# A change to a kernel

A Trainium2 kernel in raw Bass. Each change is traced through the code before it is run; then its result is given, and at the end why.

## The inputs

From the reference program:

~~~python
D_MODEL = 1024
BATCH = 1
SEQ = 1024
DEPTH = 1
CHUNK = 64
D_MIX = D_MODEL
RET_WIDTH = D_MIX // 2
RET_HEADS = 4
RET_DK = RET_WIDTH // RET_HEADS
RET_DV = RET_WIDTH // RET_HEADS
ROPE_BASE = 10000.0
GLA_WIDTH = D_MIX - RET_WIDTH
GLA_HEADS = 4
GLA_KEY_WIDTH = GLA_WIDTH // 2
GLA_DK = GLA_KEY_WIDTH // GLA_HEADS
GLA_DV = GLA_WIDTH // GLA_HEADS
GLA_GATE_RANK = 16
GLA_GATE_TAU = 16.0
D_FF = 4 * D_MODEL
LN_EPS = 1e-5
DEEPNORM_ALPHA = (2.0 * DEPTH) ** 0.25
DEEPNORM_BETA = (8.0 * DEPTH) ** -0.25
IN_SPLITS = (RET_WIDTH, RET_WIDTH, RET_WIDTH, RET_WIDTH,
             GLA_KEY_WIDTH, GLA_KEY_WIDTH, GLA_WIDTH, GLA_WIDTH, GLA_GATE_RANK)
D_IN_PROJ = sum(IN_SPLITS)
VALUE_SLOTS = (2, 6)
_first_inputs = first_inputs
_narrow_inputs = first_inputs
MEM_LEN = 256
D_MIX_2 = D_MODEL
SSD_WIDTH = D_MIX_2 // 2
SSD_HEAD_DIM = 64
SSD_HEADS = SSD_WIDTH // SSD_HEAD_DIM
SSD_GROUPS = 2
SSD_HEADS_PER_GROUP = SSD_HEADS // SSD_GROUPS
SSD_STATE = 128
SSD_CONV = 4
def setup_inputs(seed=0):
    out = dict(first_inputs(seed))
    for name, value in second_inputs(seed + 1).items():
        if name != "x":
            out[name + "_2"] = value
    return out
def setup_inputs(seed=0):
    import zlib
    import numpy as np
    out = dict(_drawn_inputs(seed))
    spreads = {}
    factors = {}
    for name, (base, spread) in spreads.items():
        noise = np.random.default_rng([zlib.crc32(name.encode()), seed]).standard_normal(out[name].shape)
        drawn = base * np.exp(spread * noise) if base else spread * noise
        out[name] = jnp.asarray(drawn.astype(out[name].dtype))
    for name, factor in factors.items():
        out[name] = (out[name] * factor).astype(out[name].dtype)
    return out
~~~

## The kernel

This version passes the check below. Parts that the changes do not touch are left out, as marked.

~~~python
from contextlib import ExitStack
import numpy as np
import concourse.bass as bass
from concourse import mybir
P = 128
SEQ = 1024
D = 1024
TT = SEQ // P
KT = D // P
HALF = 512
CHUNK = 64
EPS = 1e-5
# ... lines 13 to 18 left out
M_SCALE = 1 / 32
# ... lines 20 to 25 left out
COLS = {}
# ... lines 27 to 62 left out
def program(nc, I, out, block_decay):
    ctx = ExitStack()
    with ctx:
# ... lines 66 to 69 left out
        R = sb("R", [P, TT, D])
        XT = sb("XT", [P, 2, KT, SEQ], F16)
# ... lines 72 to 75 left out
        S = sb("S", [P, 15, 1024])
# ... lines 77 to 79 left out
        MV = sb("MV", [P, 8, 2])
        SD = sb("SD", [P, 3, 8])
        MODC = sb("MODC", [P, 4, 8])
        SM = sb("SM", [P, 88])
        PS = ctx.enter_context(nc.psum_tensor("PS", [P, 8, 512], F32))
        IDENT, LE, GT, ONES = (BASE[:, i, :] for i in range(4))
        TMP = S[:, 13:15, :].rearrange("p a n -> p (a n)").rearrange("p (q n) -> p q n", n=HALF)
        def col(name, i=0, n=1):
            at = COLS[name][0] + i
            return COL[:, at:at + n]
# ... lines 90 to 92 left out
        w_split = sem("w_split")
        w_used = sem("w_used")
        job_done = sem("job_done")
# ... lines 96 to 99 left out
        var_ready = sem("var_ready")
# ... lines 101 to 113 left out
        par_in = {n: sem(f"par_{n}") for n in ("ret", "gla", "ln1", "ln2", "rg", "s5", "iota", "ln1_2", "ln2_2", "ln3_2")}
        rows_ready = sem("rows_ready")
# ... lines 116 to 131 left out
        C = {n: i for i, n in enumerate(names)}
# ... lines 133 to 144 left out
        RU.update({n: unit(R, i) for n, i in dict(qd=0, kn=1, a=2, rs=3, on=4, g1=5).items()})
# ... lines 146 to 148 left out
        GU.update({n: unit(R, i) for n, i in dict(e1=0, e2=1, eb=2, ebl=3, p1=4, p2=5).items()})
        GU.update(v=unit(S, 4, 2), gg=unit(R, 6, 2), on=unit(R, 0, 2), gw=S[:, 11, 512:768],
# ... lines 151 to 161 left out
        def mod_columns(chunk):
            v = {0: 0, 1: 1, 3: 2, 4: 3}[chunk // 2]
            return MODC[:, v, 4 * (chunk % 2):4 * (chunk % 2) + 4], col("b_mod", 8 * v + 4 * (chunk % 2), 4)
# ... lines 165 to 169 left out
        SIDE = {"out": 104, "mlp1": 120}
# ... lines 171 to 187 left out
        XU = XT[:, :, :, :].rearrange("p l k n -> p (l k n)").bitcast(F32).rearrange("p (a n) -> p a n", a=8)
# ... lines 189 to 204 left out
        SSD_TILES = [[2 * g, 2 * g + 1, 4 + g, 6 + g] for g in range(2)]
        MEMT = Hf[:, 0:2048].bitcast(F16).rearrange("p (l k m) -> p l k m", l=2, k=KT)
        VE = [Hf[:, 2048:3072], Hf[:, 6144:7168]]
        KE = Hf[:, 4096:6144].rearrange("p (k m) -> p k m", k=KT)
        KV = nc.dram_tensor("kv_scratch", (P, 4, 1024), F32, kind="Internal").ap()
        KTC = unit(S, 4, 2).rearrange("p (k m) -> p k m", k=KT)
        VR = S[:, 6:8, :]
# ... lines 212 to 217 stand in the diff
        WIDE["s5rg"] = 311
        WIDE["o2a"] = 323
        WIDE["s5"] = 339
        WIDE["o2"] = 343
        WIDE["q"] = 359
        WIDE["wo"] = 375
        WIDE["mlp2"] = 391
# ... lines 225 to 227 left out
        SSD_SIDES = 6 + 31
# ... lines 229 to 237 left out
        def ssd_side(g, t, what):
            at = SIDE["ssd"] + g * SSD_SIDES
            if what == "xn":
                return at + t
            if what == "bn":
                return at + 4 + t
            at += 6
            if what in ("cb", "seg"):
                return at + (0 if t == 0 else 4 * t - 2) + (what == "seg")
            return at + (4 * t + 4 if t < 7 else 30) + (what == "st")
        def att_side(h, what, i):
            at = SIDE["att"] + 12 * h
            return at + {"s": (0, 1, 3, 5), "t": (2, 4, 6, 7), "o": (8, 9, 10, 11)}[what][i]
# ... lines 251 to 264 left out
        ln_rows = sem("ln_rows")
# ... lines 266 to 285 left out
        def _(sp):
            sp.dma_start(BASE[:], I["k_base"].rearrange("p (a n) -> p a n", a=4)).then_inc(consts_in, 16)
            sp.dma_start(COL[:], I["cols"]).then_inc(consts_in, 16)
            sp.dma_start(R[:], I["x"][0].rearrange("(t p) f -> p t f", p=P)).then_inc(x_in, 16)
# ... lines 290 to 296 left out
            for i, at in enumerate((2 * D, 5 * D)):
                sp.dma_start(S[:, (9, 12)[i], :], I["b_ada"][:, at:at + D].to_broadcast([P, D])).then_inc(gate_b_in, 16)
# ... lines 299 to 303 left out
            def wide_chunk(c, pieces):
                width = sum(n for _, _, n in pieces)
                for hf in range(2):
                    dst = WS[:, hf, 0:4 * width].rearrange("p (k n) -> p k n", k=4)
                    at, parts = 0, []
# ... lines 309 to 316 left out
            def mlp_stream(c0, w1, w2):
                wide_chunk(c0, [(w1, 0, HALF)])
                with sp.Fori(0, NF - 1) as j:
                    for hf in range(2):
                        sp.wait_ge(w_stage_free, 2 * (c0 + 1) + hf + 1 + 4 * j)
# ... lines 322 to 324 left out
                    for hf in range(2):
                        sp.wait_ge(w_stage_free, 2 * (c0 + 2) + hf + 1 + 4 * j)
# ... lines 327 to 363 left out
        def _(pool):
            pool.sem_inc(w_stage_free, 2)
            def split(slot, hi_done):
                for hf in range(2):
                    pool.wait_ge(w_hi, hi_done + hf)
                    pool.tensor_tensor(WB[:, slot, 1, hf * 2048:(hf + 1) * 2048], WS[:, hf, :],
                                       WB[:, slot, 0, hf * 2048:(hf + 1) * 2048],
                                       ALU.subtract).then_inc(w_stage_free, 1)
                pool.drain().then_inc(w_split, 1)
            def split_narrow(c, width):
                n = 4 * width
                for hf in range(2):
                    pool.wait_ge(w_hi, 2 * c + 1 + hf)
                    pool.tensor_tensor(WB[:, c % 2, 1, hf * n:(hf + 1) * n], WS[:, hf, 0:n],
                                       WB[:, c % 2, 0, hf * n:(hf + 1) * n],
                                       ALU.subtract).then_inc(w_stage_free, 1)
                pool.drain().then_inc(w_split, 1)
            def s5_share():
                B = SB5
                def whole_turns(j):
                    pool.wait_ge(s5_ph, j + 1)
                    pool.tensor_tensor(B["ph"][j], B["ph"][j], B["turns"][j], ALU.subtract).then_inc(s5_turns, 1)
# ... lines 386 to 417 left out
            def residual(tail, first, rows_at):
                pool.wait_ge(ln_rows, tail + 1)
# ... lines 420 to 453 left out
            pool.wait_ge(par_in["ln3_2"], 32)
            for t in range(TT):
                pool.wait_ge(rows_ready, 8 * 6 + t + 1)
# ... lines 457 to 461 left out
        def _(pe):
# ... lines 463 to 478 left out
            def gemm(o, lhs, rhs, n, first=True, last=True):
                for k in range(n):
                    (ah, al), (bh, bl) = lhs(k), rhs(k)
                    pe.matmul(o, ah, bh, start=(first and k == 0), stop=False, skip_group_check=True)
                    pe.matmul(o, ah, bl, start=False, stop=False, skip_group_check=True)
                    mm = pe.matmul(o, al, bh, start=False, stop=(last and k == n - 1), skip_group_check=True)
                return mm
            def hilo(t, k, a, b):
                return t[:, 0, k, a:b], t[:, 1, k, a:b]
            def chunk_used():
                pe.drain().then_inc(w_used, 1)
            def early_rows(c, A, t, ready=None):
                if t == 0:
                    pe.wait_ge(w_split, c + 1)
# ... lines 493 to 512 left out
            for n in range(4):
                b = wide_bank()
                pe.wait_ge(ada_acc, n + 1)
                mod_matmuls(b, [S[:, 7 + n // 2, (n % 2) * HALF:(n % 2 + 1) * HALF]]).then_inc(job_done, 1)
                J[0] += 1
            def late_job(i):
# ... lines 519 to 527 left out
                mm.then_inc(job_done, 1)
                J[0] += 1
            pe.wait_ge(rows_ready, 8)
# ... lines 531 to 536 left out
            pe.wait_ge(w_split, C["glr"] + 1)
            W = wide(C["glr"], 16)
            for hf in range(2):
                b = wide_bank()
                gemm(PS[0:16, b, :], lambda k: hilo(W, k, 0, 16), lambda k: hilo(XT, k, hf * HALF, (hf + 1) * HALF),
                     KT).then_inc(job_done, 1)
                J[0] += 1
            chunk_used()
            def project_job(W, j):
# ... lines 546 to 555 left out
                mm.then_inc(job_done, 1)
                J[0] += 1
            RU = ret_units
            def gate_job(pr, j):
                W = wide(C[f"gg{pr}"], 256)
# ... lines 561 to 565 left out
                mm.then_inc(job_done, 1)
                J[0] += 1
            for h in range(-1, 4):
                if h < 3:
                    pe.wait_ge(w_split, C[f"ret{h + 1}"] + 1)
                    W = wide(C[f"ret{h + 1}"])
                else:
                    pe.wait_ge(w_split, C["gg0"] + 1)
                for j in range(8):
# ... lines 575 to 628 left out
                    if j == 7:
                        if h < 3:
                            chunk_used()
                        if h == 3:
                            pe.wait_ge(w_split, C["gla0"] + 1)
# ... lines 634 to 647 left out
            for pr in range(2):
                pe.wait_ge(w_split, C[f"gla{pr}"] + 1)
                W = wide(C[f"gla{pr}"])
                pe.wait_ge(par_in["gla"], 32)
# ... lines 652 to 672 left out
                for j in range(TT):
                    b = side_bank()
                    hh, r = j % 2, slice(64 * (j % 2), 64 * (j % 2) + 64)
                    for u in range(2):
                        t = 2 * (j // 2) + u
                        for f, (ks, qs) in enumerate((("e2", "p1"), ("e1", "p2"))):
                            at = (2 * u + f) * P
                            mm = pe.matmul(PS[:, b, at:at + P], GU[ks][r, t * P:(t + 1) * P],
# ... lines 681 to 701 left out
                for g in range(4):
# ... lines 703 to 707 left out
                    for u in range(4):
                        t = 4 * (g % 2) + u
                        for hh in (g // 2,):
                            at = u * P
                            for f in range(2):
                                mm = pe.matmul(PS[:, b, at:at + P], GU["a"][:, hh, t, f, :],
                                               v3[:, t, hh * P:(hh + 1) * P], start=(f == 0), stop=False,
                                               skip_group_check=True)
                            for cc in range(2):
# ... lines 717 to 720 left out
                                mm = pe.matmul(PS[64 * cc:64 * cc + 64, b, at:at + P],
# ... lines 722 to 725 left out
                if pr == 0:
                    pe.wait_ge(w_split, C["gg1"] + 1)
                    for j in range(4):
                        gate_job(1, j)
                    chunk_used()
# ... lines 731 to 737 left out
            def rows_gemm(A, ks, t, cols, W):
                b = wide_bank()
                mm = gemm(PS[:, b, 0:cols[1] - cols[0]], lambda k: hilo(A, ks[k], t * P, (t + 1) * P),
                          lambda k: hilo(W, ks[k], *cols), len(ks))
                mm.then_inc(job_done, 1)
                J[0] += 1
            def transpose_half(hf, src):
# ... lines 745 to 764 stand in the diff
                need = rr[0]
                def later():
                    pe.wait_ge(rows_ready, need)
                    transpose_half(1, src)
                rest[0] = later
            rr = [8]
            rest = [None]
# ... lines 772 to 774 left out
            def mlp(c0, src, last):
                def hidden_job(W, j, par, extra):
                    hf, f = j // 4, j % 4
                    b = wide_bank(extra=extra)
                    gemm(PS[:, b, :], lambda k: hilo(W, k, f * P, (f + 1) * P),
                         lambda k: hilo(XT, k, hf * HALF, (hf + 1) * HALF), KT).then_inc(job_done, 1)
                    J[0] += 1
                def down_job(W, j, par, extra):
                    t, n = j // 2, j % 2
                    b = wide_bank(extra=extra)
                    gemm(PS[:, b, :], lambda k: (H[:, 0, 4 * par + k, t * P:(t + 1) * P],
                                                 H[:, 1, 4 * par + k, t * P:(t + 1) * P]),
                         lambda k: hilo(W, k, n * HALF, (n + 1) * HALF), 4).then_inc(job_done, 1)
                    J[0] += 1
                q0 = pieces
                pe.wait_ge(w_split, c0 + 1)
                for j in range(8):
# ... lines 792 to 795 left out
                    hidden_job(wide(c0), j, 0, 0)
                chunk_used()
                def pair(u, extra2, extra):
                    c = c0 + 1 + 2 * u
                    pe.wait_ge(w_split, c + 1 + extra2)
                    for j in range(8):
                        hidden_job(wide(c), j, (u + 1) % 2, extra)
                    chunk_used()
                    pe.wait_ge(w_split, c + 2 + extra2)
# ... lines 805 to 807 left out
                    chunk_used()
# ... lines 809 to 813 left out
                pe.wait_ge(w_split, c0 + 2 * NF)
                pe.wait_ge(piece_done, q0 + 8 * NF)
                for j in range(16):
                    down_job(deep(c0 + 2 * NF - 1), j, 1, 0)
                    if j == 10 and not last:
                        pe.wait_ge(rows_ready, rr[0] + 4)
                        transpose_half(0, src)
                chunk_used()
                if not last:
                    second_half(src)
            mlp(C["mlp1"], lambda t: R[:, t, :], False)
            pieces += 8 * NF + 16
            pe.wait_ge(piece_done, pieces - 8)
            pe.wait_ge(w_split, C["z"] + 1)
            W = wide(C["z"])
            for t in range(4):
                rows_gemm(XT, range(KT), t, (0, HALF), W)
            rest[0]()
            pe.wait_ge(piece_done, pieces)
            for t in range(4, 8):
                rows_gemm(XT, range(KT), t, (0, HALF), W)
            chunk_used()
# ... lines 836 to 843 left out
            def columns_job(W, f, hf):
                b = wide_bank()
                gemm(PS[:, b, :], lambda k: hilo(W, k, f * P, (f + 1) * P),
                     lambda k: hilo(XT, k, hf * HALF, (hf + 1) * HALF), KT).then_inc(job_done, 1)
                J[0] += 1
            def key_job(i):
# ... lines 850 to 852 left out
                if q == 0:
                    pe.wait_ge(w_split, C[f"wk{n}"] + 1)
                W = wide(C[f"wk{n}"])
# ... lines 856 to 860 left out
                mm.then_inc(job_done, 1)
# ... lines 862 to 864 left out
            def value_job(i):
                n, m = i // 2, i % 2
                if m == 0:
                    pe.wait_ge(w_split, C[f"wv{n}"] + 1)
                W = wide(C[f"wv{n}"])
                b = wide_bank()
                gemm(PS[:, b, :], lambda k: hilo(MEMT, k, m * P, (m + 1) * P),
                     lambda k: hilo(W, k, 0, HALF), KT).then_inc(job_done, 1)
# ... lines 873 to 876 left out
            for g in range(2):
                pe.wait_ge(w_split, C[f"ssd{g}"] + 1)
                W = wide(C[f"ssd{g}"])
                for j in range(8):
                    if g == 0 and j == 4:
                        pe.wait_ge(w_split, C["dt"] + 1)
# ... lines 883 to 886 left out
                        mm.then_inc(job_done, 1)
# ... lines 888 to 942 left out
            pe.wait_ge(w_split, C["s5rg"] + 1)
            W = wide(C["s5rg"])
            for j in range(4):
                columns_job(W, j // 2, j % 2)
            pe.wait_ge(rows_ready, rr[0] + 8)
# ... lines 948 to 957 left out
            pe.wait_ge(w_split, C["rgg"] + 1)
            W = wide(C["rgg"], 256)
# ... lines 960 to 962 left out
            pe.wait_ge(par_in["rg"], 32)
# ... lines 964 to 973 left out
            for n in range(2):
                pe.wait_ge(w_split, C[f"o2_{n}"] + 1)
# ... lines 976 to 978 left out
            pe.wait_ge(par_in["s5"], 32)
            bw = XU[:, 0:2, :].rearrange("p a n -> p (a n)").rearrange("p (i j n) -> p i j n", i=2, j=8)
            cw = XU[:, 2:4, :].rearrange("p a n -> p (a n)").rearrange("p (i j n) -> p i j n", i=2, j=8)
            for j in range(9):
# ... lines 983 to 988 left out
                if j >= 1:
# ... lines 990 to 996 left out
                    for hf in range(2):
# ... lines 998 to 1002 left out
                        if jj % 4 == 3:
                            mm.then_inc(job_done, 1)
# ... lines 1005 to 1027 left out
            pe.wait_ge(w_split, C["wq0"] + 1)
# ... lines 1029 to 1034 left out
            def between(h, q):
# ... lines 1036 to 1040 left out
                elif h < 3:
                    if h == 1 and q == 0:
                        pe.wait_ge(w_split, C["wq1"] + 1)
# ... lines 1044 to 1092 left out
        def _(act):
# ... lines 1094 to 1097 left out
            def wide_in():
                j = J[0]
                J[0] += 1
                act.wait_ge(job_done, j + 1)
                return j % 4
# ... lines 1103 to 1113 left out
            def to_pieces(bank, hi, func, scale=1.0, bias=0.0):
                to_tmp(PS[:, bank, :], func, scale, bias).then_inc(tmp_full, 1)
                act.activation(hi, PS[:, bank, :], func, scale=scale, bias=bias).then_inc(evac[bank], 1)
            def half_of(t, k, hf):
                return t[:, 0, k, hf * HALF:(hf + 1) * HALF]
            def root(n):
                NS[0] += 1
                act.wait_ge(var_ready, NS[0])
                act.activation(SD[:, 1, 0:n], SD[:, 0, 0:n], ACT.Sqrt).then_inc(sd_ready, 1)
            def root_at(t):
                NS[0] += 1
                act.wait_ge(var_ready, NS[0])
                act.activation(SD[:, 1, t:t + 1], SD[:, 0, t:t + 1], ACT.Sqrt).then_inc(sd_ready, 1)
            NT = [0]
            def normalise(dst, t):
                NT[0] += 1
                act.wait_ge(norm_ready, NT[0])
                act.activation(dst, R[:, t, :], ACT.Identity, scale=SD[:, 2, t:t + 1],
                               bias=SM[:, 40 + t:41 + t]).then_inc(rows_ready, 1)
# ... lines 1133 to 1140 left out
            def round_chunk(c):
                for hf in range(2):
                    round_half(c % 2, hf, 4 * narrow.get(c, HALF), loaded_at[c], c + 1)
            act.wait_ge(consts_in, 32)
            act.activation(SM[:, 0:8], col("c", 0, 8), ACT.Silu).then_inc(silu_c, 1)
# ... lines 1146 to 1150 left out
            def load_late(i):
                act.wait_ge(*((job_done, LATE_JOBS[i - 1] + 1) if i else (ada_free, 8)))
# ... lines 1153 to 1158 left out
            act.dma_start(S[:, 11, :].rearrange("p (a h n) -> p a h n", a=2, h=4), I["k_ret"]).then_inc(par_in["ret"], 16)
            act.dma_start(S[:, 5:7, :], I["k_rope"]).then_inc(par_in["ret"], 16)
# ... lines 1161 to 1180 left out
            for h in range(-1, 4):
                nxt = h < 3
                if nxt:
                    if h >= 0:
                        act.wait_ge(mix_v, mv_ret(h, "rot"))
                    for j in range(4):
                        b = wide_in()
                        if j == 1 and h >= 0:
                            for g in range(2):
# ... lines 1190 to 1193 left out
                                act.activation(RU["kn"][:, g * HALF:(g + 1) * HALF], PS[:, bb, :], ACT.Copy,
                                               scale=col("k_decay", h)).then_inc(evac[bb], 1)
# ... lines 1196 to 1198 left out
                else:
                    for g in range(2):
# ... lines 1201 to 1204 left out
                        act.activation(RU["kn"][:, g * HALF:(g + 1) * HALF], PS[:, bb, :], ACT.Copy,
                                       scale=col("k_decay", h)).then_inc(evac[bb], 1)
# ... lines 1207 to 1211 left out
                for j in range(4):
                    if nxt:
# ... lines 1214 to 1218 left out
                        src = PS[:, b, :].rearrange("p (t n) -> p t n", t=2)
                        act.activation(RU["v"][:, j * 256:(j + 1) * 256].rearrange("p (t n) -> p t n", t=2),
                                       src[:, :, 0:P], ACT.Copy, scale=UNSCALE)
                        act.activation(RU[f"g{(h + 1) % 2}"][:, j * 256:(j + 1) * 256].rearrange(
                            "p (t n) -> p t n", t=2), src[:, :, P:256], ACT.Silu, scale=UNSCALE).then_inc(evac[b], 1)
                    if j == 1 and h >= 0:
                        root(8)
                if nxt:
                    round_chunk(C[("ret2", "ret3", "gg0", "gla0")[h + 1]])
                if h >= 0:
                    for g in range(2):
                        K[0] = ret_side(h, "mt", g)
                        bb = side_in()
                        to_pieces(bb, half_of(H, h, g), ACT.Copy, col("ret_norm", h))
            barrier(2)
            act.dma_start(S[:, 11, 0:512].rearrange("p (a b n) -> p a b n", a=2, b=2),
                          I["k_gla"]).then_inc(par_in["gla"], 16)
            act.dma_start(S[0:16, 11, 512:768], I["gla_gate_w"][0]).then_inc(par_in["gla"], 16)
            GU = gla_units
            v3 = GU["v"].rearrange("p (t n) -> p t n", t=TT)
            for pr in range(2):
# ... lines 1240 to 1243 left out
                def queries_keys():
                    for j in range(4):
                        b = wide_in()
# ... lines 1247 to 1252 left out
                for hf in range(2):
                    b = side_in()
                    z = GU["e1"][:, hf * HALF:(hf + 1) * HALF]
                    act.activation(z, PS[:, b, :], ACT.Identity, bias=col("gate_b", pr)).then_inc(evac[b], 1)
# ... lines 1257 to 1261 left out
                act.activation(GU["e2"], GU["e2"], ACT.Ln, bias=1.0).then_inc(mix_a, 1)
# ... lines 1263 to 1267 left out
                for j in range(4):
                    b = wide_in()
# ... lines 1270 to 1274 left out
                round_chunk(C[("gla1", "out1")[pr]])
# ... lines 1276 to 1289 left out
                if pr == 0:
                    round_chunk(C["out0"])
                K[0] = k0 + 20
                for hh in range(2):
                    for hf in range(2):
                        b = side_in()
                        to_pieces(b, half_of(H, 4 + 2 * pr + hh, hf), ACT.Copy, col("gla_norm", 2 * pr + hh))
            barrier(3)
            def columns_half(hf, scale, bias):
                for k in range(KT):
                    b = side_in()
                    to_pieces(b, half_of(XT, k, hf), ACT.Identity, scale(k), bias(k))
# ... lines 1302 to 1314 stand in the diff
            K[0] = SIDE["out"]
            act.dma_start(R[:], I["x"][0].rearrange("(t p) f -> p t f", p=P)).then_inc(x_in, 16)
            load_rows("ln1", I["ln1_w"], I["ln1_b"])
            J[0] += 16
            norm_tail(2, lambda k: MODC[:, 3, k:k + 1], lambda k: MODC[:, 2, k:k + 1], C["mlp1"])
            def mlp(c0, name, lnw, lnb, last):
                def hidden(extra_j, extra_q):
                    for _ in range(8):
                        j = J[0]
                        J[0] += 1
                        act.wait_ge(job_done, j + 1 + extra_j)
# ... lines 1326 to 1333 left out
                with act.Fori(0, 3) as i:
                    for u in range(2):
                        round_next(c0 + 2 + 2 * u, i)
                        hidden(48 * i, 16 * i)
                        J[0] += 16
                        round_next(c0 + 3 + 2 * u, i)
                J[0] += 96
                Q[0] += 32
                round_next(c0 + 14)
                hidden(0, 0)
                round_next(c0 + 15)
# ... lines 1345 to 1347 left out
                load_rows(name, lnw, lnb, 0 if last else 8)
                if last:
                    for t in range(TT):
                        root_at(t)
                        normalise(R[:, t, :], t)
                    for t in range(TT):
                        act.wait_ge(res_ready, 24 + t + 1)
                        act.dma_start(out[0].rearrange("(t p) f -> p t f", p=P)[:, t, :],
# ... lines 1356 to 1362 stand in the diff
            act.wait_ge(job_done, WIDE["z"])
            for m in range(2):
                act.dma_start(VE[m], I["mem_2"][0].rearrange("(m p) f -> p m f", p=P)[:, m, :]).then_inc(mem_in, 16)
            J[0] = WIDE["z"]
            for t in range(TT):
                b = wide_in()
                act.activation(YZ[:, t, :], PS[:, b, :], ACT.Silu, scale=UNSCALE).then_inc(evac[b], 1)
            round_chunk(C["dt"])
# ... lines 1371 to 1373 left out
            act.activation(AROW, col("a_log", 0, 8), ACT.Exp)
            J[0] = ssd_wide(0, 0)
            for g in range(2):
                for f in range(4):
# ... lines 1378 to 1380 left out
                    for hf in range(2):
                        b = wide_in()
# ... lines 1383 to 1393 left out
                round_chunk(C[("wk0", "wv1")[g]])
# ... lines 1395 to 1410 left out
                if g == 0:
                    round_chunk(C["wk1"])
                for t in range(TT):
# ... lines 1414 to 1418 left out
                    if t % 2:
                        b = wide_in()
# ... lines 1421 to 1424 left out
                    if t == 3:
                        round_chunk(C[("ssd1", "s5rg")[g]])
                    if t == 7:
                        round_chunk(C[("wv0", "rgg")[g]])
# ... lines 1429 to 1438 left out
            for hf in range(2):
                for k in range(4):
                    b = side_in()
                    to_pieces(b, half_of(H, k, hf), ACT.Copy, col("ssd_norm", k))
            barrier(4)
            act.dma_start(SB5["iota"], I["k_iota"]).then_inc(par_in["iota"], 16)
            act.dma_start(S[:, 12, 0:512].rearrange("p (i f n) -> p i f n", i=2, f=2), I["rg_w"]).then_inc(par_in["rg"], 16)
            act.dma_start(S[:, 12, 512:1024].rearrange("p (k e) -> p k e", k=2),
                          I["s5_glu_w_2"][0].rearrange("(k p) e -> p k e", p=P)).then_inc(par_in["rg"], 16)
# ... lines 1448 to 1460 left out
            act.dma_start(XU[:, 0:2, :].rearrange("p a n -> p (a n)"),
                          I["s5_b"].rearrange("p i j n -> p (i j n)")).then_inc(par_in["s5"], 16)
            act.dma_start(XU[:, 2:4, :].rearrange("p a n -> p (a n)"),
                          I["s5_c"].rearrange("p i j n -> p (i j n)")).then_inc(par_in["s5"], 16)
# ... lines 1465 to 1468 left out
            act.activation(q(0), col("log_step", 0, 8), ACT.Exp).then_inc(s5_a, 1)
            K[0] = SIDE["rg"]
            for i in range(2):
                for f in range(2):
                    for hf in range(2):
                        b = side_in()
                        act.activation(S[:, (2, 8)[i] + f, hf * HALF:(hf + 1) * HALF], PS[:, b, :], ACT.Sigmoid,
                                       bias=col(("rg_ba", "rg_bx")[i], f)).then_inc(evac[b], 1)
# ... lines 1477 to 1484 left out
            act.activation(q(6), q(6), ACT.Sin, scale=-TWO_PI, bias=HALF_PI).then_inc(s5_a, 1)
# ... lines 1486 to 1515 left out
            act.wait_ge(par_in["iota"], 16)
# ... lines 1517 to 1531 left out
            for f in range(2):
                for hf in range(2):
                    b = side_in()
                    act.activation(S[:, 10 + f, hf * HALF:(hf + 1) * HALF], PS[:, b, :], ACT.Sigmoid,
                                   bias=col("s5_glu_b", f)).then_inc(evac[b], 1)
# ... lines 1537 to 1552 left out
            for n in range(2):
                for hh in range(2):
# ... lines 1555 to 1560 left out
                    for q in range(4):
# ... lines 1562 to 1569 left out
                        for u in range(2):
                            act.activation(PR[q % 2][:, u * MEM:(u + 1) * MEM], PS[:, b, u * MEM:(u + 1) * MEM],
                                           ACT.Exp, bias=SM[:, m + 2 + u:m + 3 + u],
# ... lines 1573 to 1581 left out
                        if h == 0 and q == 1:
                            round_chunk(C["wo0"])
                        if h == 2 and q == 3:
                            round_chunk(C["wo1"])
# ... lines 1586 to 1594 left out
            norm_tail(1, lambda k: col("ln2_g_2", k), lambda k: col("ln2_b_2", k), C["mlp2"])
            mlp(C["mlp2"], "ln3_2", I["ln3_g_2"], I["ln3_b_2"], True)
        @block.vector
        def _(dve):
# ... lines 1599 to 1602 left out
            def wide_in():
                j = J[0]
                J[0] += 1
                dve.wait_ge(job_done, j + 1)
                return j % 4
# ... lines 1608 to 1612 left out
            def split_piece(bank, hi, lo, extra=0):
# ... lines 1614 to 1618 left out
                dve.tensor_tensor(lo, TMP[:, q % 4, :], hi, ALU.subtract).then_inc(piece_done, 1)
            def rest_piece(k, hi, lo):
                q = Q[0]
                Q[0] += 1
                dve.wait_ge(tmp_full, q + 1)
                need_side(dve, k)
                dve.tensor_tensor(lo, TMP[:, q % 4, :], hi, ALU.subtract).then_inc(piece_done, 1)
            def barrier(n):
                dve.drain().then_inc(phase_end, 1)
# ... lines 1628 to 1634 stand in the diff
                dve.drain()
            def stats(src, t, width):
                n = width // min(width, HALF)
                for s in range(n):
                    w = width // n
                    dve.bn_stats(ST[:, t, 6 * s:6 * s + 6], src[:, s * w:(s + 1) * w])
                dve.drain()
                dve.bn_aggr(MV[:, t, :], ST[:, t, 0:6 * n])
            dve.wait_ge(x_in, 16)
            for t in range(TT):
                stats(R[:, t, :], t, D)
            dve.drain()
            dve.tensor_copy(SD[:, 0, :], MV[:, :, 1])
            dve.drain()
            inv_root(8, EPS)
            for t in range(TT):
                dve.tensor_scalar(R[:, t, :], R[:, t, :], MV[:, t, 0:1], SD[:, 2, t:t + 1],
                                  ALU.subtract, ALU.mult).then_inc(rows_ready, 1)
            dve.wait_ge(silu_c, 1)
            dve.wait_ge(consts_in, 32)
            for name in ("ret_norm", "gla_norm", "ssd_norm"):
                dve.tensor_scalar(col(name, 0, 4), col(name, 0, 4), M_SCALE, None, ALU.mult)
            dve.tensor_scalar(col("ln2_w", 0, 48), col("ln2_w", 0, 48), X_SCALE, None, ALU.mult)
            for v in (1, 3):
                dve.tensor_scalar(col("b_mod", 8 * v, 8), col("b_mod", 8 * v, 8), 1.0, None, ALU.add)
            dve.drain()
            dve.tensor_scalar(col("b_mod", 0, 32), col("b_mod", 0, 32), X_SCALE, None, ALU.mult)
            def mod_evac(chunk):
                b = wide_in()
                dst, bias = mod_columns(chunk)
                return dve.scalar_tensor_tensor(dst, PS[:, b, 0:4], X_SCALE, bias, ALU.mult,
                                                ALU.add).then_inc(evac[b], 1)
            for n in range(4):
                acc = S[:, 7 + n // 2, (n % 2) * HALF:(n % 2 + 1) * HALF]
                for hf in range(2):
                    q = 2 * n + hf
                    dve.wait_ge(ada_in[q % 4], 16 * (q // 4 + 1))
                    for j in range(4):
# ... lines 1673 to 1676 left out
                        else:
                            dve.drain()
                            last = dve.scalar_tensor_tensor(acc, w, s, acc, ALU.mult, ALU.add)
# ... lines 1680 to 1687 left out
            def late_evac(i):
                J[0] = LATE_JOBS[i]
                if i in GATE_ROWS:
                    dve.wait_ge(gate_b_in, 32)
                    unit_, hf = GATE_ROWS[i]
                    b = wide_in()
# ... lines 1694 to 1697 left out
            def columns_half(hf, dst):
                for k in range(KT):
                    K[0] += 1
                    rest_piece(K[0] - 1, dst[:, 0, k, hf * HALF:(hf + 1) * HALF], dst[:, 1, k, hf * HALF:(hf + 1) * HALF])
            for hf in range(2):
                columns_half(hf, XT)
            barrier(1)
            def head_norm(n_heads, src, dst, gate, center):
                for i in range(n_heads):
                    dve.bn_stats(ST[:, i, 0:6], src(i))
                dve.drain()
                for i in range(n_heads):
                    dve.bn_aggr(MV[:, i, :], ST[:, i, 0:6])
                dve.drain()
                if center:
                    dve.tensor_copy(SD[:, 0, 0:n_heads], MV[:, 0:n_heads, 1])
# ... lines 1714 to 1727 left out
            dve.wait_ge(par_in["ret"], 32)
# ... lines 1729 to 1746 left out
            for h in range(4):
# ... lines 1748 to 1758 left out
                for g in range(2):
                    K[0] = ret_side(h, "u", g)
                    b = side_in()
                    for u in range(4):
                        n = 4 * g + u
                        src = PS[:, b, u * P:(u + 1) * P]
# ... lines 1765 to 1769 left out
                        else:
                            dve.drain()
                            last = dve.scalar_tensor_tensor(nxt, RU["rs"][:, n * P:(n + 1) * P], block_decay[h],
# ... lines 1773 to 1780 left out
                src = lambda i: PS[:, (b0, b1)[i // 4], (i % 4) * P:(i % 4 + 1) * P]
# ... lines 1782 to 1793 left out
            dve.wait_ge(par_in["gla"], 32)
            chunks = lambda x: x.rearrange("p (c n) -> p c n", n=CHUNK)
            for pr in range(2):
                k0 = gla_side(pr)
                dve.wait_ge(mix_a, ma_gla(pr, 0))
                dve.scalar_tensor_tensor(GU["e1"], GU["e1"], 0.0, GU["e2"], ALU.min, ALU.subtract)
# ... lines 1800 to 1806 left out
                dve.tensor_tensor(chunks(GU["bm"]), b3, b3[:, :, 31:32].to_broadcast([P, 16, CHUNK]), ALU.subtract)
                dve.tensor_tensor(chunks(GU["ebl"]), b3[:, :, 63:64].to_broadcast([P, 16, CHUNK]), b3, ALU.subtract)
# ... lines 1809 to 1835 left out
                for g in range(2):
                    banks = (side_in(), side_in())
                    for u in range(8):
                        c = 8 * g + u
                        b = banks[u % 2]
                        src = PS[:, b, (u // 2) * P:(u // 2 + 1) * P]
                        if c == 15:
                            break
                        if c == 0:
                            last = dve.tensor_copy(GU["st"][:, 1, :], src)
                        else:
                            dve.drain()
                            last = dve.scalar_tensor_tensor(GU["st"][:, c + 1, :], GU["st"][:, c, :],
                                                            SM[:, 16 + c:17 + c], src, ALU.mult, ALU.add)
# ... lines 1850 to 1852 left out
                for i in range(2):
                    b0 = side_in()
                    b1 = side_in()
                    src = lambda x: PS[:, (b0, b1)[x // 4], (x % 4) * P:(x % 4 + 1) * P]
                    head_norm(8, src, lambda x: GU["on"][:, x * 256 + i * P:x * 256 + (i + 1) * P], None, False)
# ... lines 1858 to 1867 left out
            def scale_rows(at=0):
                for i in range(at, at + 2):
                    dve.tensor_scalar(S[:, i, :], S[:, i, :], ALPHA, None, ALU.mult)
                return dve.drain()
            def hand_over(t):
                dve.scalar_tensor_tensor(SM[:, 40 + t:41 + t], MV[:, t, 0:1], -1.0, SD[:, 2, t:t + 1],
                                         ALU.mult, ALU.mult)
                dve.drain().then_inc(norm_ready, 1)
# ... lines 1876 to 1891 stand in the diff
                if gate is None:
                    dve.scalar_tensor_tensor(r, PS[:, b, :], 1 / (W_SCALE * scale), r, ALU.mult,
                                             ALU.add).then_inc(evac[b], 1)
                    return
                dve.scalar_tensor_tensor(tmp, PS[:, b, :], 1 / (W_SCALE * scale), S[:, gate, n * HALF:(n + 1) * HALF],
                                         ALU.mult, ALU.mult).then_inc(evac[b], 1)
                dve.drain()
                if first:
                    dve.scalar_tensor_tensor(r, r, ALPHA, tmp, ALU.mult, ALU.add)
                else:
                    dve.tensor_tensor(r, r, tmp, ALU.add)
            def norm_twice(t):
                norm_rows(t, EPS, plain=False)
# ... lines 1905 to 1931 stand in the diff
                        hf, f = j // 4, j % 4
                        bank = J[0] % 4
                        J[0] += 1
                        split_piece(bank, H[:, 0, 4 * par_ + f, hf * HALF:(hf + 1) * HALF],
                                    H[:, 1, 4 * par_ + f, hf * HALF:(hf + 1) * HALF], extra_q)
                def down(extra_j, tail):
                    for j in range(16):
# ... lines 1939 to 1941 left out
                        dve.wait_ge(job_done, jj + 1 + extra_j)
                        gated_add(jj % 4, j // 2, j % 2, gate, False, F_SCALE)
                        if tail and j % 2 == 1:
                            dve.drain()
                            norm_rows(j // 2, EPS)
                            if j == 7 and not last:
                                columns_half(0, XT)
# ... lines 1949 to 1959 left out
                if not last:
                    dve.wait_ge(par_in[par], 32)
                    scale_rows(8).then_inc(ln_rows, 1)
                down(0, True)
                if not last:
                    columns_half(1, XT)
# ... lines 1966 to 1988 left out
            def step_sizes():
                J[0] = WIDE["dt"]
                b = wide_in()
                dve.scalar_tensor_tensor(DT, PS[:, b, 0:64].rearrange("p (t h) -> p t h", t=TT), UNSCALE,
                                         col("dt_bias", 0, 8).rearrange("p (a h) -> p a h", a=1).to_broadcast([P, TT, 8]),
# ... lines 1994 to 2003 left out
            def convolve(dst, raw, weight, bias, signal=None):
                dve.drain()
                dve.tensor_scalar(dst, raw, weight(3), bias, ALU.mult, ALU.add)
# ... lines 2007 to 2098 left out
            for t in range(TT):
                dve.tensor_scalar(YZ[:, t, :], YZ[:, t, :], SD[:, 2, t:t + 1], None, ALU.mult).then_inc(rows_ready, 1)
# ... lines 2101 to 2184 left out
            dve.tensor_scalar(H[:, 0, 6:8, :], S[:, 2:4, :], M_SCALE, None, ALU.mult)
            dve.drain()
            dve.scalar_tensor_tensor(H[:, 1, 6:8, :], S[:, 2:4, :], M_SCALE, H[:, 0, 6:8, :], ALU.mult,
                                     ALU.subtract)
            dve.drain().then_inc(rg_v, 1)
            early_out(4)
            dve.wait_ge(par_in["s5"], 32)
# ... lines 2192 to 2195 left out
            for j in range(8):
# ... lines 2197 to 2210 left out
                dve.tensor_tensor(gre, gre, mv, ALU.subtract)
# ... lines 2212 to 2224 left out
                dve.tensor_tensor(hre, hre, mv, ALU.subtract)
                dve.drain().then_inc(s5_v, 1)
            J[0] = WIDE["s5"]
            for f in range(2):
                for hf in range(2):
                    b = wide_in()
                    c = slice(hf * HALF, (hf + 1) * HALF)
                    dve.scalar_tensor_tensor(S[:, 8 + f, c], S[:, f, c], col("s5_d", f), PS[:, b, :],
# ... lines 2233 to 2237 left out
            dve.drain()
            dve.wait_ge(s5_im, 8)
            dve.tensor_scalar(H[:, 0, 4:6, :], S[:, 8:10, :], M_SCALE, None, ALU.mult)
            dve.drain()
            dve.scalar_tensor_tensor(H[:, 1, 4:6, :], S[:, 8:10, :], M_SCALE, H[:, 0, 4:6, :], ALU.mult,
                                     ALU.subtract)
            barrier(5)
# ... lines 2245 to 2264 stand in the diff
            for h in range(4):
                def maxima(q):
                    K[0] = att_side(h, "s", q)
                    b = side_in()
                    m = 64 + 16 * (q % 2)
                    dve.tensor_reduce(SM[:, m:m + 2], PS[:, b, :].rearrange("p (u m) -> p u m", u=2), AX.X, ALU.max)
                    dve.drain()
# ... lines 2272 to 2291 left out
def packed(x):
# ... lines 2293 to 2311 left out
    for n in ("ln2_w", "ln2_b", "ln1_g_2", "ln1_b_2", "ln2_g_2", "ln2_b_2"):
# ... lines 2313 to 2316 left out
    for name, (at, n) in COLS.items():
        out[:, at:at + n] = parts[name]
# ... lines 2319 to 2334 left out
_SENT = ["x", "w_ada", "b_ada", "w_in", "gla_gate_w", "w_out", "ln1_w", "ln1_b", "w_ff1", "w_ff2", "ln2_w", "ln2_b",
# ... lines 2336 to 2355 left out
~~~

## The check

Each version is built for the chip and then run in the instruction-level simulator with its race detector on. The run must end, and the outputs must be finite and agree with the reference within bounds. A version can fail by a data race, a semaphore race, a deadlock, NaN or inf, wrong values, a read of memory that it has not written, or a refusal by the build. The simulator fills memory that was never written with NaN and refuses most reads of bytes that still belong to an earlier tile.

## Change 1, to the kernel above

~~~diff
--- before.py
+++ after.py
@@ -212,6 +212,7 @@
         QC = [S[:, 8 + i, :] for i in range(4)]
         PTC = S[:, 2:4, :]
         PR = [S[:, 12, i * HALF:(i + 1) * HALF] for i in range(2)]
+        OUT_ORDER = [(n, t) for first in (0, 4) for n in range(2) for t in range(first, first + 4)]
         WIDE["z"] = 278
         WIDE["dt"] = 290
         WIDE["ssd"] = 287
@@ -745,20 +746,21 @@
                 for k in range(KT):
                     transpose_rows(src, 4 * hf, k)
             def out_projection(c0, A, src, ks=range(KT), started=False):
-                for n in range(2):
-                    pe.wait_ge(w_split, c0 + n + 1)
+                for n, t in OUT_ORDER:
+                    if t in (0, 4):
+                        pe.wait_ge(w_split, c0 + n + 1)
                     W = wide(c0 + n)
-                    for t in range(TT):
-                        if started and n == 0 and t < 4:
-                            gemm(PS[:, J[0] % 4, :], lambda k: hilo(A, 6 + k, t * P, (t + 1) * P),
-                                 lambda k: hilo(W, 6 + k, 0, HALF), 2, first=False).then_inc(job_done, 1)
-                            J[0] += 1
-                        else:
-                            rows_gemm(A, ks, t, (0, HALF), W)
-                        if n == 1 and t == 5:
-                            pe.wait_ge(rows_ready, rr[0] + 4)
-                            transpose_half(0, src)
-                    chunk_used()
+                    if started and n == 0 and t < 4:
+                        gemm(PS[:, J[0] % 4, :], lambda k: hilo(A, 6 + k, t * P, (t + 1) * P),
+                             lambda k: hilo(W, 6 + k, 0, HALF), 2, first=False).then_inc(job_done, 1)
+                        J[0] += 1
+                    else:
+                        rows_gemm(A, ks, t, (0, HALF), W)
+                    if t == 7:
+                        chunk_used()
+                    if (n, t) == (1, 5):
+                        pe.wait_ge(rows_ready, rr[0] + 4)
+                        transpose_half(0, src)
                 second_half(src)
             def second_half(src):
                 rr[0] += 8
@@ -1302,13 +1304,16 @@
             def load_rows(name, w, bias, at=0):
                 act.dma_start(S[:, at, :], w.to_broadcast([P, D])).then_inc(par_in[name], 16)
                 act.dma_start(S[:, at + 1, :], bias.to_broadcast([P, D])).then_inc(par_in[name], 16)
-            def norm_tail(roots, scale, bias, first):
-                round_chunk(first)
+            def norm_tail(roots, scale, bias, first, early=False):
+                if early:
+                    round_chunk(first)
                 for t in range(TT):
                     for _ in range(roots):
                         root_at(t)
                     normalise(S[:, 2 + t % 4, :] if roots == 2 else R[:, t, :], t)
                     if t == 3:
+                        if not early:
+                            round_chunk(first)
                         columns_half(0, scale, bias)
                 round_chunk(first + 1)
                 columns_half(1, scale, bias)
@@ -1356,7 +1361,7 @@
                                       R[:, t, :]).then_inc(stored, 16)
                     act.wait_ge(stored, 16 * TT)
                 else:
-                    norm_tail(1, lambda k: col("ln2_w", k), lambda k: col("ln2_b", k), C["z"])
+                    norm_tail(1, lambda k: col("ln2_w", k), lambda k: col("ln2_b", k), C["z"], early=True)
             K[0] = SIDE["mlp1"]
             J[0] = 86
             mlp(C["mlp1"], "ln2", I["ln2_w"], I["ln2_b"], False)
@@ -1628,7 +1633,8 @@
                 dve.wait_ge(phase_end, N_ENGINES * n)
             def inv_root(n, eps, at=None):
                 c = slice(0, n) if at is None else slice(at, at + 1)
-                dve.tensor_scalar(SD[:, 0, c], SD[:, 0, c], eps, None, ALU.add).then_inc(var_ready, 1)
+                var = SD[:, 0, c] if at is None else MV[:, at, 1:2]
+                dve.tensor_scalar(SD[:, 0, c], var, eps, None, ALU.add).then_inc(var_ready, 1)
                 NS[0] += 1
                 dve.wait_ge(sd_ready, NS[0])
                 dve.reciprocal(SD[:, 2, c], SD[:, 1, c])
@@ -1876,16 +1882,17 @@
             def norm_rows(t, eps, plain=True):
                 stats(R[:, t, :], t, D)
                 dve.drain()
-                dve.tensor_copy(SD[:, 0, t:t + 1], MV[:, t, 1:2])
-                dve.drain()
                 inv_root(1, eps, at=t)
                 if plain:
                     return hand_over(t)
-                dve.tensor_scalar(R[:, t, :], R[:, t, :], MV[:, t, 0:1], SD[:, 2, t:t + 1], ALU.subtract, ALU.mult)
-                dve.drain()
-                dve.tensor_tensor(R[:, t, :], R[:, t, :], S[:, 0, :], ALU.mult)
-                dve.drain()
-                return dve.tensor_tensor(R[:, t, :], R[:, t, :], S[:, 1, :], ALU.add)
+                dve.scalar_tensor_tensor(R[:, t, :], R[:, t, :], MV[:, t, 0:1], S[:, 0, :], ALU.subtract, ALU.mult)
+                dve.drain()
+                return dve.scalar_tensor_tensor(R[:, t, :], R[:, t, :], SD[:, 2, t:t + 1], S[:, 1, :], ALU.mult,
+                                                ALU.add)
+            def wide_job(at, n, t):
+                j = at + OUT_ORDER.index((n, t))
+                dve.wait_ge(job_done, j + 1)
+                return j % 4
             def gated_add(b, t, n, gate, first, scale):
                 r = R[:, t, n * HALF:(n + 1) * HALF]
                 tmp = S[:, 6, (t % 2) * HALF:(t % 2 + 1) * HALF]
@@ -1905,27 +1912,30 @@
                 dve.drain()
                 stats(R[:, t, :], t, D)
                 dve.drain()
-                dve.tensor_copy(SD[:, 0, t:t + 1], MV[:, t, 1:2])
-                dve.drain()
                 inv_root(1, EPS * ALPHA ** 2, at=t)
                 hand_over(t)
             K[0] = SIDE["out"]
             J[0] = WIDE["out"]
             dve.wait_ge(x_in, 32)
-            for n in range(2):
-                if n == 1:
-                    dve.wait_ge(par_in["ln1"], 32)
-                    scale_rows()
-                for t in range(TT):
+            late_adds = {2: (4, 5), 3: (6, 7)}
+            at = J[0]
+            for t in range(4):
+                dve.drain()
+                gated_add(wide_job(at, 0, t), t, 0, 9, True, M_SCALE)
+            dve.wait_ge(par_in["ln1"], 32)
+            scale_rows()
+            for t in range(TT):
+                dve.drain()
+                gated_add(wide_job(at, 1, t), t, 1, 9, True, M_SCALE)
+                dve.drain()
+                norm_twice(t)
+                for u in late_adds.get(t, ()):
                     dve.drain()
-                    b = wide_in()
-                    gated_add(b, t, n, 9, True, M_SCALE)
-                    if n == 1:
-                        dve.drain()
-                        norm_twice(t)
-                        if t == 3:
-                            columns_half(0, XT)
+                    gated_add(wide_job(at, 0, u), u, 0, 9, True, M_SCALE)
+                if t == 3:
+                    columns_half(0, XT)
             columns_half(1, XT)
+            J[0] += 2 * TT
             def mlp(gate, par, last):
                 def hidden(par_, extra_q):
                     for j in range(8):
@@ -2245,20 +2255,24 @@
             def out_rows(par, scale):
                 if par == "ln2_2":
                     dve.wait_ge(res_ready, 16)
-                for n in range(2):
-                    if n == 1:
-                        dve.wait_ge(par_in[par], 32)
-                        scale_rows().then_inc(ln_rows, 1)
-                    for t in range(TT):
+                at = J[0]
+                for t in range(4):
+                    dve.drain()
+                    gated_add(wide_job(at, 0, t), t, 0, None, False, scale)
+                dve.wait_ge(par_in[par], 32)
+                scale_rows().then_inc(ln_rows, 1)
+                for t in range(TT):
+                    dve.drain()
+                    gated_add(wide_job(at, 1, t), t, 1, None, False, scale)
+                    dve.drain()
+                    norm_rows(t, EPS)
+                    for u in late_adds.get(t, ()):
                         dve.drain()
-                        b = wide_in()
-                        gated_add(b, t, n, None, False, scale)
-                        if n == 1:
-                            dve.drain()
-                            norm_rows(t, EPS)
-                            if t == 3:
-                                columns_half(0, XT)
+                        gated_add(wide_job(at, 0, u), u, 0, None, False, scale)
+                    if t == 3:
+                        columns_half(0, XT)
                 columns_half(1, XT)
+                J[0] += 2 * TT
             K[0] = SIDE["o2"]
             J[0] = WIDE["o2"]
             out_rows("ln1_2", M_SCALE)
~~~

### Trace

1. Hunks in order.
 - Tables: `OUT_ORDER` = (0,t0-3), (1,t0-3), (0,t4-7), (1,t4-7).
 - PE `out_projection`: walks that order; touches `w_split`, `w_used`, the four wide banks, `job_done`.
 - ACT `norm_tail`: `round_chunk(first)` moves to after `normalise` of t=3 unless `early`; the call with `C["z"]` passes `early=True`.
 - DVE `inv_root`: with `at`, reads `MV[:, at, 1:2]` instead of `SD[:, 0, c]`.
 - DVE `norm_rows`: loses a copy and drain, and turns three vector ops into two. `wide_job` is new.
 - DVE `norm_twice`: loses the same copy and drain. The first out loop is reordered with `late_adds`, and `J[0] += 2 * TT` is added.
 - DVE `out_rows`: the same reorder.

2. Job numbering. PE issues index 0-3 = (0,0..3), 4-7 = (1,0..3), 8-11 = (0,4..7), 12-15 = (1,4..7). `wide_job` takes `at + OUT_ORDER.index((n, t))`, waits `job_done >= j + 1`, and returns `j % 4`. For (0,4): j = at+8, wait at+9, bank (at+8)%4. PE increments once per job in that same order, and the skill's tensor page states that matmuls complete in program order, so the count names the right job. Asking for job 7 after jobs 8 and 9 merely waits for a smaller value on the same rising count.

3. Bank reuse: does every bank get emptied in the order PE refills it? DVE consumption order is 0,1,2,3 | 4 | 5 | 6,8,9 | 7,10,11 | 12 | 13 | 14 | 15. By residue relative to `at`: 0,4,8,12; 1,5,9,13; 2,6,10,14; 3,7,11,15. Each residue is ascending, so each `evac[b]` counts in the same order as PE's jobs on that bank. The body of `wide_bank` is left out; its per-bank count stays valid under this order. No two engines meet in a bank.

4. Cycle between PE and DVE, by hand. PE job 8 needs job 4 emptied (t=0), job 9 needs 5 (t=1), and job 10 needs 6 (t=2, before the late adds). DVE at t=2 then waits for jobs 8 and 9, whose requirements are already met. At t=3 DVE takes job 7, which releases PE job 11; the late adds take 10 and 11. Then `columns_half(0, XT)` waits on `tmp_full` from ACT. PE's `transpose_half(0, src)` comes after index 13: jobs 12 and 13 need 8 and 9 emptied, done at t=2. Had those late adds come after the columns, PE could never have reached the transposes; here they precede them.

5. Cycle through ACT. ACT normalises t=0..3, each needing `norm_ready` from `hand_over(t)`, which precedes the late adds of the same t. Then `round_chunk(first)` overwrites the weight slot of chunk c0, so it needs `w_used` for c0, now incremented at (0,7), index 11. Job 11 needs only job 7 emptied, which DVE does at t=3 before its norm. Kept at the top, the rounding would have blocked ACT's roots, which job 11 needs through DVE; the move removes that. After the rounding, `columns_half(0, ...)` waits for PE's side banks; PE waits `rows_ready` at `rr[0] + 4`, satisfied by `normalise` of t=3. Jobs 14 and 15 need 10 and 11 emptied. DVE continues with 12 after its columns, and ACT with t=4. The chain ends.

6. Weight chunks. `if t in (0, 4): pe.wait_ge(w_split, c0 + n + 1)` gives waits c0+1, c0+2, c0+1, c0+2. The second is now needed at job 4, not 8. For the first out, `round_chunk(C[("gla1", "out1")[pr]])` precedes `barrier(3)`. For o2, PE already waits for both `o2_{n}` before the s5 work. For wo, `round_chunk(C["wo1"])` sits inside the heads loop. So no split waits on a DVE out add in the printed lines. `chunk_used()` fires at (0,7), then (1,7), keeping count c0+3 then c0+4, and its `pe.drain()` covers the last read of each chunk. Slots c0%2 and (c0+1)%2 both stay live until then, since chunks first and first+1 wait on those counts.

7. Pool. The body of `residual` is mostly left out, and so is the pool's call that splits `first`. In the printed parts nothing ACT or DVE does before t=3 waits on that split. PE needs it only at the next phase's `w_split` wait. A pool that splits first now waits for ACT's t=3 rounding, which step 5 reaches without the pool. `load_rows` for the later norms is also left out in part; DVE now waits `par_in[par]` after four adds rather than eight, and no printed load waits for jobs 4-7.

8. The `early` case. In the MLP the last chunks are used in the old order, and the `z` call keeps the rounding at the top. The other printed calls, for `mlp1` and `mlp2`, follow an out projection. The remaining call is left out; it follows o2 by the order of the DVE code and takes the default.

9. The started path. `if started and n == 0 and t < 4` still covers indices 0-3, so the pre-accumulated banks are the same `J[0] % 4` and are finished before any later job. Lambdas over `W` and `t` are consumed inside the call, so rebinding `W` each trip does no harm.

10. `inv_root`: are the bytes of `MV[:, at, 1:2]` complete? `stats` ends with `bn_aggr(MV[:, t, :], ...)`, and both callers put `dve.drain()` after it. The operand is [P,1] in SBUF, like its output `SD[:, 0, c]`. On the second norm of the same t, the overwrite of `SD[:, 0, t]` comes after `sd_ready` of the first, so ACT has read it. Calls without `at` keep reading SD. A left-out caller using `at` without MV cannot be judged here.

11. `norm_rows` algebra. Old: ((R−m)·r)·w + b. New: (R−m)·w, drain, ·r + b, with r in `SD[:, 2, t]` behind the drain after `reciprocal`. Operand order matches the existing call `(dst, in0, scalar, in1, op0, op1)`. Output equals in0 exactly, and all inputs start at partition 0, so the skill's warning on differing quadrants does not apply. `norm_twice` drains before the second `stats`. Rounding differs only at fp32 level.

12. Late adds and hazards on DVE. Each is preceded by `dve.drain()`, so the temporary `S[:, 6, ...]` of the previous add has been read. With `first=True`, each half of rows 4-7 is scaled by ALPHA once: half 0 in the late add, half 1 at its own t, and the norm follows both. ACT at that time touches rows 0-3 and `S[:, 2:6]`, disjoint from rows 4-7 and `S[:, 6]`. After the t=3 late adds, `columns_half` touches TMP and XT only, and t=4 begins with a drain. `S[:, 2 + t % 4]` for t=4 is rewritten after ACT's first columns, which wait for the transposes that read it.

13. Counts after the loops. `J[0] += 2 * TT` adds 16, replacing sixteen `wide_in` calls. ACT's own `J[0] += 16` is unchanged. `late_adds` is bound in the DVE body before `out_rows` runs.

14. Weighing: no fault is established. The riskiest new access is ACT's overwrite of chunk c0's slot, closed by `if t == 7: chunk_used()` together with the rounding placed after t=3. The remaining doubt lies in the left-out pool and load lines. The forecast is that it passes.

Verdict before the run: it passes the check (chance of passing: 87 in 100).

### Result

The version passed the check. It also gave the right result on a Trainium2 chip.

## Why change 1 passed

A near version deadlocked:

~~~text
DeadlockException: Deadlock detected!
simulate(): machine quiescent with 43 timeline(s) still parked — deadlock:
  core 0 I-12032: parked on SemWait { wait: SyncWait { sync_type: semaphore, id: 105, ant_name: Some("w_used"), wait_mode: sem_ge_imm, wait_value: Some(12), wait_reg: None }, receive_overhead_ns: 4 }
  core 0 I-15006: parked on SemWait { wait: SyncWait { sync_type: semaphore, id: 119, ant_name: Some("sd_ready"), wait_mode: sem_ge_imm, wait_value: Some(10), wait_reg: None }, receive_overhead_ns: 7 }
[cut]
~~~

From that version to this one:

~~~diff
--- before.py
+++ after.py
@@ -1305,6 +1305,7 @@
                 act.dma_start(S[:, at, :], w.to_broadcast([P, D])).then_inc(par_in[name], 16)
                 act.dma_start(S[:, at + 1, :], bias.to_broadcast([P, D])).then_inc(par_in[name], 16)
-            def norm_tail(roots, scale, bias, first):
-                round_chunk(first)
+            def norm_tail(roots, scale, bias, first, early=False):
+                if early:
+                    round_chunk(first)
                 for t in range(TT):
                     for _ in range(roots):
@@ -1312,4 +1313,6 @@
                     normalise(S[:, 2 + t % 4, :] if roots == 2 else R[:, t, :], t)
                     if t == 3:
+                        if not early:
+                            round_chunk(first)
                         columns_half(0, scale, bias)
                 round_chunk(first + 1)
@@ -1359,5 +1362,5 @@
                     act.wait_ge(stored, 16 * TT)
                 else:
-                    norm_tail(1, lambda k: col("ln2_w", k), lambda k: col("ln2_b", k), C["z"])
+                    norm_tail(1, lambda k: col("ln2_w", k), lambda k: col("ln2_b", k), C["z"], early=True)
             K[0] = SIDE["mlp1"]
             J[0] = 86
~~~

The likeliest place to break was the later release of chunk c0's weight slot. `OUT_ORDER` puts (0, 7) at index 11, so `chunk_used()` for chunk c0 now follows job 11. With four wide banks, job 11 needs job 7's bank emptied, which DVE does at t=3. Reaching t=3 needs ACT's roots for rows 0, 1 and 2, because `inv_root` waits on `sd_ready`.

ACT must therefore not wait for chunk c0's release before serving those roots. The line that keeps this right is `if not early: round_chunk(first)` under `if t == 3:`. By then DVE can take job 7, and PE can issue job 11 and release the chunk.

The near version had `round_chunk(first)` unconditionally at the top of `norm_tail`. Its message shows I-12032 parked on `w_used` at 12 and I-15006 on `sd_ready` at 10. These are likely ACT's rounding wait and DVE's first row of the first out phase: one root at the start, four retention and four GLA roots make nine, some of them in left-out lines. DVE then waits for ACT, ACT for PE's release, and PE for a bank from DVE.

The deciding rule, that a semaphore wait cannot pass before its increments arrive, comes from the code and the message. The `C["z"]` call keeps the early rounding; its MLP code has no `OUT_ORDER`.

The trace in hindsight. Step 5 decided it: it named the cycle that rounding at the top would make, and the near run bears that out. Step 4 supplied the bank counts, and they recount: job 11 needs 7, and jobs 12 and 13 need 8 and 9.



Steps 3, 7 and 8 rested partly on left-out lines: the body of `wide_bank`, the pool's `residual` and loads, and one `norm_tail` call. Step 10 also left open an unseen `inv_root` caller with `at`. The pass settles these doubts for the checker, and the right result was also seen on a chip.

To carry over. When jobs are reordered so that a weight chunk is released later, trace every wait on that release and check that its engine has already served the roots that the releasing job needs, through the PSUM banks, first.
